# A change to a kernel

A Trainium2 kernel in raw Bass. Each change is traced through the code before it is run; then its result is given, and at the end why.

## The inputs

From the reference program:

~~~python
D_MODEL = 1024
BATCH = 1
SEQ = 256
DEPTH = 2
CONV_WIDTH = 512
CONV_HEADS = 8
CONV_HEAD_DIM = CONV_WIDTH // CONV_HEADS
CONV_K = 3
GMLP_WIDTH = 512
GMLP_HEADS = 4
GMLP_HEAD_DIM = GMLP_WIDTH // GMLP_HEADS
CHUNK = 128
MIX_WIDTH = CONV_WIDTH + GMLP_WIDTH
IN_PROJ_WIDTH = 3 * CONV_WIDTH + 2 * GMLP_WIDTH
D_FF_DENSE = 2816
N_EXPERTS = 8
TOP_K = 2
D_FF_EXPERT = 3584
N_DENSE = (DEPTH + 1) // 2
N_MOE = DEPTH // 2
ALPHA = (2 * DEPTH) ** 0.25
BETA = (8 * DEPTH) ** -0.25
LN_EPS = 1e-5
RMS_EPS = 1e-6
kernel_name = "hybrid_conv_sgu_moe_deepnorm"
_drawn_inputs = setup_inputs
def setup_inputs(seed: int = 0) -> dict:
    key = jax.random.key(seed)
    ks = jax.random.split(key, 24)
    n = jax.random.normal
    f32 = jnp.float32
    return {
        "x": n(ks[0], (BATCH, SEQ, D_MODEL), f32),
        "w_in": n(ks[1], (DEPTH, D_MODEL, IN_PROJ_WIDTH), f32) * D_MODEL ** -0.5,
        "conv_w": n(ks[2], (DEPTH, CONV_K, CONV_WIDTH), f32) * CONV_K ** -0.5,
        "v_g": 1.0 + 0.01 * n(ks[3], (DEPTH, GMLP_WIDTH), f32),
        "v_b": 0.01 * n(ks[4], (DEPTH, GMLP_WIDTH), f32),
        "w_s": n(ks[5], (DEPTH, GMLP_HEADS, CHUNK, CHUNK), f32) * CHUNK ** -0.5,
        "b_s": 1.0 + 0.01 * n(ks[6], (DEPTH, GMLP_HEADS, CHUNK), f32),
        "out_g": 1.0 + 0.01 * n(ks[7], (DEPTH, MIX_WIDTH), f32),
        "w_out": n(ks[8], (DEPTH, MIX_WIDTH, D_MODEL), f32) * (BETA * MIX_WIDTH ** -0.5),
        "ln1_g": 1.0 + 0.01 * n(ks[9], (DEPTH, D_MODEL), f32),
        "ln1_b": 0.01 * n(ks[10], (DEPTH, D_MODEL), f32),
        "ln2_g": 1.0 + 0.01 * n(ks[11], (DEPTH, D_MODEL), f32),
        "ln2_b": 0.01 * n(ks[12], (DEPTH, D_MODEL), f32),
        "w_gate": n(ks[13], (N_DENSE, D_MODEL, D_FF_DENSE), f32) * D_MODEL ** -0.5,
        "w_up": n(ks[14], (N_DENSE, D_MODEL, D_FF_DENSE), f32) * D_MODEL ** -0.5,
        "w_down": n(ks[15], (N_DENSE, D_FF_DENSE, D_MODEL), f32) * (BETA * D_FF_DENSE ** -0.5),
        "w_router": n(ks[16], (N_MOE, D_MODEL, N_EXPERTS), f32) * D_MODEL ** -0.5,
        "we_gate": n(ks[17], (N_MOE, N_EXPERTS, D_MODEL, D_FF_EXPERT), f32) * D_MODEL ** -0.5,
        "we_up": n(ks[18], (N_MOE, N_EXPERTS, D_MODEL, D_FF_EXPERT), f32) * D_MODEL ** -0.5,
        "we_down": n(ks[19], (N_MOE, N_EXPERTS, D_FF_EXPERT, D_MODEL), f32) * (BETA * D_FF_EXPERT ** -0.5),
    }
def setup_inputs(seed=0):
    import zlib
    import numpy as np
    out = dict(_drawn_inputs(seed))
    spreads = {}
    factors = {'v_g': 8.0,
     'v_b': 8.0,
     'b_s': 8.0,
     'out_g': 8.0,
     'ln1_g': 3.076,
     'ln1_b': 2.963,
     'ln2_g': 3.458,
     'ln2_b': 3.134}
    for name, (base, spread) in spreads.items():
        noise = np.random.default_rng([zlib.crc32(name.encode()), seed]).standard_normal(out[name].shape)
        drawn = base * np.exp(spread * noise) if base else spread * noise
        out[name] = __import__('jax').numpy.asarray(drawn.astype(out[name].dtype))
    for name, factor in factors.items():
        out[name] = (out[name] * factor).astype(out[name].dtype)
    return out
~~~

## The kernel

This version passes the check below. Parts that the changes do not touch are left out, as marked.

~~~python
import concourse.bass as bass
from concourse import mybir
from contextlib import ExitStack
P = 128
BANK = 512
DEPTH = 2
ALPHA = (2 * DEPTH) ** 0.25
LN_EPS = 1e-5
RMS_EPS = 1e-6
TINY = 2.0 ** -126
TOP_K = 2
def hybrid_trunk_kernel(nc, x_in, w_in, conv_w, v_g, v_b, w_s, b_s, out_g, w_out, ln1_g, ln1_b, ln2_g, ln2_b,
# ... lines 13 to 20 left out
    _, TOK, D = x_in.shape
# ... lines 22 to 28 left out
    E = we_gate.shape[1]
    FF_D = w_gate.shape[2]
    FF_E = we_gate.shape[3]
# ... lines 32 to 35 left out
    HALF = 2 * P
    COL = 512
    MIX = 2 * 5 + 4
# ... lines 39 to 41 left out
    QUARTERS = 4
    WIDE = FF_E // QUARTERS
    PART = WIDE // 2
    BLOCKS = WIDE // P
    N_UNITS = E * QUARTERS
    U_PIECES = 12
    LIGHTS = 4
    HEAVIES = E - LIGHTS
    OTHERS = E - 1
    FEW = P // 2
    MOE_PIECES = U_PIECES * N_UNITS
    DENSE_AT = MIX
    MIX1_AT = DENSE_AT + 3 * GROUPS
    MOE_AT = MIX1_AT + MIX
    assert FF_D % HALF == 0 and FF_E % COL == 0 and BLOCKS == 7 and PART <= BANK
# ... lines 57 to 63 left out
    ORDER = "HHH" + "LH" * 12 + "H" + "L" * QUARTERS
    assert ORDER.count("H") == HEAVIES * QUARTERS and ORDER.count("L") == LIGHTS * QUARTERS
    def light(i):
        return ORDER[i] == "L"
    def number(i):
        return ORDER[:i + 1].count(ORDER[i])
    def expert_step(i):
        return divmod(number(i) - 1, QUARTERS)
    def units(kind, k):
        return [i for i in range(N_UNITS) if ORDER[i] == kind and expert_step(i)[0] == k]
    def rank(kind, k):
        return k if kind == "L" else LIGHTS + k - 1
    def first_row(kind, k):
        return k * P if kind == "H" else HEAVIES * P + k * FEW
    LAST_ONE = ("L", LIGHTS - 1)
    FETCHED = (("L", 0), ("H", 1), ("L", 1), ("H", 2), ("L", 2), ("H", 3), LAST_ONE)
    VISITS = ((2, 0), (3, 1), (8, 2), (10, 3), (13, 4), (16, 5), (20, 6))
    KEPT = sorted([ek for ek in FETCHED if ek != LAST_ONE] + [("H", 0)], key=lambda ek: units(*ek)[-1])
    SUM_AT = (1, 4, 5, 6)
    PICK_AT = 7
    def visit_at(i):
        return next((j for j, v in enumerate(VISITS) if v[0] == i), None)
    def visits_before(f):
        return next(j for j, v in enumerate(VISITS) if v[1] == f)
    def fetch_at(i):
# ... lines 89 to 106 stand in the diff
            return ctx.enter_context(nc.sbuf_tensor(name, shape, dt))
        def sem(name):
            return ctx.enter_context(nc.semaphore(name))
        raw = sb("raw", [P, RING, PIECE])
        w_hi = sb("w_hi", [P, PARTS, PIECE], f32r)
        w_lo = sb("w_lo", [P, PARTS, PIECE], f32r)
        x = sb("x", [P, NT, D])
# ... lines 114 to 117 left out
        ln_rows = sb("ln_rows", [P, 2, D])
# ... lines 119 to 122 left out
        before = sb("before", [P, P], f32r)
# ... lines 124 to 134 left out
        token_of = numbers[:, 8:8 + OTHERS]
        expert_of = numbers[:, 24:24 + OTHERS]
# ... lines 137 to 144 left out
        hT_hi = sb("hT_hi", [P, WIDE], f32r)
        hT_lo = sb("hT_lo", [P, WIDE], f32r)
        h_e = sb("h_e", [P, WIDE])
# ... lines 148 to 151 left out
        ys_rows = sb("ys_rows", [P, D])
        more_rows = sb("more_rows", [P, D])
        slot_rows = nc.dram_tensor("slot_rows", [HEAVIES * P + (LIGHTS - 1) * FEW, D], f32, kind="Internal").ap()
        token_rows = nc.dram_tensor("token_rows", [TOK, D], f32, kind="Internal").ap()
# ... lines 156 to 222 left out
        key = ranking[:, 0:E]
# ... lines 224 to 244 left out
        turn = ctx.enter_context(nc.psum_tensor("turn", [P, 4, BANK], f32))
# ... lines 246 to 262 left out
        hi_done, split_done, piece_used = sem("hi_done"), sem("split_done"), sem("piece_used")
# ... lines 264 to 296 left out
        tokens_written, tokens_summed, tokens_known, tokens_loaded = (
            sem(n) for n in ("tokens_written", "tokens_summed", "tokens_known", "tokens_loaded"))
        slots_written, slots_read = sem("slots_written"), sem("slots_read")
        e_silu, e_h, e_hT, e_hT_hi, e_hT_lo, ys_kept, ys_written, scattered, acc_added = (
            sem(n) for n in ("e_silu", "e_h", "e_hT", "e_hT_hi", "e_hT_lo", "ys_kept", "ys_written", "scattered",
                             "acc_added"))
        rows_chosen, rows_loaded = sem("rows_chosen"), [sem(f"rows_loaded{k}") for k in range(TOP_K)]
# ... lines 304 to 342 left out
        def _(sp):
            def load(p, src):
                if p >= RING:
                    sp.wait_ge(*split_of(p - RING))
                dst = raw[:, p % RING, 0:filled(p)].rearrange("p (k f) -> p k f", k=src.shape[1])
                sp.dma_start(dst, src).then_inc(slot_filled[p % RING], 16)
# ... lines 349 to 352 left out
            def rows(w, r0):
                return w[r0:r0 + HALF, :].rearrange("(j p) d -> p j d", p=P)
            def mixer(at, l, between):
                for i, c0 in enumerate((3 * CW + GW, CW, 2 * CW, 0, 3 * CW)):
                    for half in range(2):
                        if i:
                            load(at + 2 * i + half, columns(w_in[l], c0 + half * HALF))
                        elif l:
                            load(at + half, half_rows(w_in[l], half, c0, GW))
                    between(i)
                for i in range(4):
                    load(at + 10 + i, rows(w_out[l], i * HALF))
            def small_inputs(i):
                if i == 2:
                    sp.dma_start(ws_raw, w_s.rearrange("l h t s -> t (l h) s")).then_inc(ws_loaded, 16)
                if i == 1:
                    for j, a in enumerate((v_g, v_b)):
                        sp.dma_start(v_rows[:, j, :], a[0].partition_broadcast(P)).then_inc(vrows_loaded, 16)
                if i == 3:
                    sp.dma_start(bs_rows[:], b_s.partition_broadcast(P)).then_inc(bs_loaded, 16)
                if i == 4:
                    for j, a in enumerate((ln1_g, ln1_b)):
                        sp.dma_start(ln_rows[:, j, :], a[0].partition_broadcast(P)).then_inc(ln_loaded, 16)
                    sp.dma_start(wr[:], w_router[0].rearrange("(k p) e -> p k e", p=P)).then_inc(wr_loaded, 16)
            def load_x(n):
                for half in range(2):
                    cols = slice(half * BANK, (half + 1) * BANK)
                    sp.dma_start(x[:, n, cols], x_in[0, n * P:(n + 1) * P, cols]).then_inc(x_loaded[n][half], 16)
            def load_first(p):
                src = columns(w_in[0], 3 * CW + GW + p * HALF)
                dst = raw[:, p, :].rearrange("p (k f) -> p k f", k=KD)
                for c, (piece, k0, k1) in enumerate(FIRST):
                    if piece == p:
                        sp.dma_start(dst[:, k0:k1, :], src[:, k0:k1, :]).then_inc(first_filled[c], 16)
# ... lines 387 to 391 left out
            for half in range(2):
                p = DENSE_AT + half
                sp.wait_ge(*split_of(p - RING))
                dst = raw[:, p % RING, :].rearrange("p (k i f) -> p k i f", k=KD // 2, i=2)
                for i, w in enumerate((w_gate, w_up)):
                    sp.dma_start(dst[:, :, i, :], half_rows(w[0], half, 0, HALF)).then_inc(slot_filled[p % RING], 16)
            for j in range(1, GROUPS):
                load(dense_gate(j), columns(w_gate[0], j * HALF))
                load(dense_up(j), columns(w_up[0], j * HALF))
                load(dense_down(j - 1), rows(w_down[0], (j - 1) * HALF))
            load(dense_down(GROUPS - 1), rows(w_down[0], (GROUPS - 1) * HALF))
            mixer(MIX1_AT, 1, lambda i: None)
            def expert_rows(w, kind, k):
                if (kind, k) == ("H", 0):
                    return w[0, 0].rearrange("(k p) f -> p k f", p=P)
                return w[0, ds(ranked_expert[rank(kind, k)], 1)].rearrange("o (k p) f -> p (o k) f", p=P)
            def expert_part(w, kind, k, r0, n):
# ... lines 409 to 430 stand in the diff
            sp.wait_ge(out_written, 16 * len(OUT_PARTS))
        @block.gpsimd
        def _(pool):
# ... lines 434 to 462 left out
            def layer_norm(number, following):
# ... lines 464 to 466 left out
                for i, a in enumerate(following):
                    pool.dma_start(ln_rows[:, i, :], a.partition_broadcast(P)).then_inc(ln_reloaded, 16)
            for l in range(DEPTH):
# ... lines 470 to 473 left out
                if l == 0:
                    pool.wait_ge(v_ready, NT)
                    for i, a in enumerate((v_g, v_b)):
# ... lines 477 to 482 left out
            def write_rows(j):
                kind, k = KEPT[j]
                r0 = first_row(kind, k)
                pool.wait_ge(ys_kept, j + 1)
                count = FEW if kind == "L" else P
                pool.dma_start(slot_rows[r0:r0 + count, :], ys_rows[0:count, :]).then_inc(ys_written, 16)
            def fetch_tokens(f):
                pool.wait_ge(tokens_known, f // 2 + 1)
# ... lines 491 to 507 left out
            for j, (n, k) in enumerate(ROWS):
                if n:
                    pool.wait_ge(acc_added, added(j - TOP_K + 1))
# ... lines 511 to 515 left out
        def _(act):
            r0 = 0
            for src in (conv_w.rearrange("l k (c p) -> (l k c) p", p=P),
# ... lines 519 to 521 left out
                act.dma_start(chan_rows[r0:r0 + n, :], src).then_inc(chan_loaded, 16)
                r0 += n
            def split_hi(p):
                act.wait_ge(slot_filled[p % RING], 16 * fills(p))
                if p >= PARTS:
                    act.wait_ge(piece_used, upto(p - PARTS))
                nc.scalar.copy(w_hi[:, p % PARTS, 0:filled(p)], raw[:, p % RING, 0:filled(p)]).then_inc(hi_done, 1)
            def splits(first, last):
                for p in range(first, last + 1):
                    split_hi(p)
            def used(p):
                act.wait_ge(piece_used, upto(p))
# ... lines 534 to 546 left out
            def row_variance(number, n, to=squared):
# ... lines 548 to 552 left out
                nc.scalar.activation(var_eps[:, 2 + n:3 + n], squares[:, n:n + 1], ACT.Identity, bias=eps_ln,
                                     scale=1.0 / D).then_inc(ln_var, 1)
# ... lines 555 to 564 left out
            for l in range(DEPTH):
# ... lines 566 to 630 left out
                splits(at + 14, at + 15)
                if l == 0:
# ... lines 633 to 635 left out
                    split_hi(DENSE_AT + 2)
                    round_tile(1, 1)
                    split_hi(DENSE_AT + 3)
                    nc.scalar.preload_act_table(ACT.Silu)
                    for j in range(GROUPS):
                        p = DENSE_AT + 3 * j + 3
                        if j == 0:
                            used(dense_up(0))
                            nc.scalar.activation(silu_buf[:, 0], accp[:, 0:2, 0:HALF], ACT.Silu).then_inc(silu_ready, 1)
                            split_hi(p + 1)
# ... lines 646 to 648 left out
                            split_hi(p + 2)
                            continue
                        used(dense_gate(j))
                        nc.scalar.copy(gate_rest, turn[:, 0:2, HALF:BANK]).then_inc(gate_copied, 1)
                        split_hi(p)
                        act.wait_ge(gate_summed, j)
                        nc.scalar.activation(silu_buf[:, j % 2], silu_buf[:, j % 2], ACT.Silu).then_inc(silu_ready, 1)
                        if j < GROUPS - 1:
                            used(dense_up(j))
                            nc.scalar.copy(up_rest, turn[:, 2:4, HALF:BANK]).then_inc(up_copied, 1)
                            split_hi(p + 1)
                        act.wait_ge(h_whole, j + 1)
                        nc.scalar.copy(h_hi[:, j % 2], h_buf[:, j % 2]).then_inc(h_hi_ready, 1)
                        split_hi(p + 2 if j < GROUPS - 1 else p + 1)
# ... lines 663 to 665 left out
                    split_hi(MIX1_AT + 2)
                    round_tile(2, 1)
                    split_hi(MIX1_AT + 3)
                    nc.scalar.preload_act_table(ACT.Gelu)
            for n in range(NT):
# ... lines 671 to 675 left out
                if n:
                    split_hi(MOE_AT + 2)
                act.wait_ge(ln_norm, transposed(2, n, 1))
                nc.scalar.copy(x_hi[:, n, :], x[:, n, :]).then_inc(x_hi_ready, 1)
            split_hi(MOE_AT + 3)
            nc.scalar.preload_act_table(ACT.Exp)
            for b in range(2):
                act.wait_ge(gathered, b + 1)
                nc.scalar.copy(xg_hi[0][:, 4 * b:4 * b + 4, :], slots_lo[:, 4 * b:4 * b + 4, :]).then_inc(xg_hi_ready, 1)
            act.wait_ge(gap_ready, 1)
# ... lines 686 to 698 stand in the diff
                nc.scalar.copy(hT_hi[:], hT_bank).then_inc(e_hT_hi, 1)
            def silu_few(i):
                act.wait_ge(e_hT, i + 1)
                nc.scalar.activation(gateT_few, gateT_bank, ACT.Silu).then_inc(few_silu, 1)
            def round_few(i):
                act.wait_ge(few_h, number(i))
                nc.scalar.copy(hT_packed[:, :, 0:FEW], hT_few.rearrange("p (b t) -> p b t", t=FEW)).then_inc(e_hT_hi, 1)
            def round_last_h():
                silu_few(N_UNITS - 1)
# ... lines 708 to 718 stand in the diff
                    nc.scalar.copy(ys_rows[0:FEW, :], few_sum[FEW:P, :]).then_inc(few_y_low, 1)
                else:
                    nc.scalar.copy(ys_rows[:], y_sum).then_inc(ys_kept, 1)
# ... lines 722 to 724 left out
            def round_tokens(j):
                _, f = VISITS[j]
                kind, k = FETCHED[f]
                act.wait_ge(xg_turned, j + 1)
                if kind == "L":
# ... lines 730 to 733 left out
            def scale_tokens(n):
                act.wait_ge(x_lo_ready, NT + 1)
                act.wait_ge(tokens_written, 16 * NT)
                nc.scalar.activation(x[:, n, :], x[:, n, :], ACT.Copy, scale=ALPHA).then_inc(acc_added, 1)
            def leave_turned(i):
                if visit_at(i) is not None:
                    round_tokens(visit_at(i))
# ... lines 741 to 771 stand in the diff
                    act.wait_ge(half_summed, c + 1)
                    nc.scalar.copy(ys_hi[:, cols], last_sum(cols)).then_inc(last_ys_hi, 1)
            def finish_variances():
                act.wait_ge(*split_of(MOE_AT + MOE_PIECES - 1))
                for n in range(NT):
                    row_variance(3, n, raw[:, 0, 0:D])
            def overflow(e):
                def load(j, src):
                    if j >= 2:
                        act.wait_ge(over_split, over_piece(e, j - 2))
                    act.dma_start(raw[:, j % 2, :].rearrange("p (k f) -> p k f", k=src.shape[1]),
                                  src).then_inc(over_loaded, 16)
# ... lines 784 to 788 left out
                wg, wu = (w[0, ds(e, 1)].rearrange("o (k p) f -> p (o k) f", p=P) for w in (we_gate, we_up))
# ... lines 790 to 793 left out
                for s in range(STEPS):
                    for i, w in enumerate((wg, wu)):
                        for half in range(2):
                            load(6 * s + 2 * i + half,
# ... lines 798 to 803 left out
                    for half in range(2):
                        r0 = (2 * s + half) * HALF
                        load(6 * s + 4 + half, we_down[0, ds(e, 1), r0:r0 + HALF].rearrange("o (p j) d -> p (o j) d", j=2))
# ... lines 807 to 816 left out
            fullest = act.value_load(most_i, min_val=0, max_val=TOK)
# ... lines 818 to 820 left out
            with act.Else():
                finish_rounding()
                act.wait_ge(*split_of(MOE_AT + MOE_PIECES - 1))
# ... lines 824 to 829 left out
        def _(dve):
# ... lines 831 to 837 left out
            def split_lo(p):
                dve.wait_ge(hi_done, p - 1)
                n = filled(p)
                rest_of(w_lo[:, p % PARTS, 0:n], raw[:, p % RING, 0:n], w_hi[:, p % PARTS, 0:n]).then_inc(split_done, 1)
            def splits(first, last):
                for p in range(first, last + 1):
                    split_lo(p)
            def used(p):
                dve.wait_ge(piece_used, upto(p))
# ... lines 847 to 862 left out
            def negative_mean(n):
                nc.vector.tensor_scalar(neg_mean[:, n:n + 1], row_sums[:, 2 * n:2 * n + 1],
                                        row_sums[:, 2 * n + 1:2 * n + 2], -1.0 / D, ALU.add, ALU.mult).then_inc(row_mean, 1)
# ... lines 866 to 1140 left out
            low_rows(0, slice(0, D))
            low_rows(1, slice(0, BANK))
            low_rows(1, slice(BANK, D))
# ... lines 1144 to 1152 left out
            splits(MOE_AT + 2, MOE_AT + 3)
            dve.wait_ge(gap_exp, 1)
            step(nc.vector.tensor_scalar_add(den, exp_gap, 1.0))
            step(nc.vector.reciprocal(g_first, den))
            step(nc.vector.tensor_tensor(g_second, exp_gap, g_first, ALU.mult))
            nc.vector.tensor_tensor(combine, first_oh, bcast(g_first), ALU.mult)
            step(nc.vector.tensor_tensor(tmp_e, second_oh, bcast(g_second), ALU.mult))
# ... lines 1160 to 1166 stand in the diff
                rest_of(hT_lo[:], hT_bank, hT_hi[:]).then_inc(e_hT_lo, 1)
            def times_few(i):
                dve.wait_ge(few_silu, number(i))
                nc.vector.tensor_tensor(hT_few, upT_bank, gateT_few, ALU.mult).then_inc(few_h, 1)
            def rest_of_few(i):
                dve.wait_ge(e_hT_hi, i + 1)
                rest_of(hT_packed[:, :, FEW:P], hT_few.rearrange("p (b t) -> p b t", t=FEW),
                        hT_packed[:, :, 0:FEW]).then_inc(e_hT_lo, 1)
            def rest_of_last_h():
                times_few(N_UNITS - 1)
                for half, (b0, b1) in enumerate(H_HALVES):
                    dve.wait_ge(e_hT_hi, N_UNITS + half)
                    rest_of(hT_packed[:, b0:b1, FEW:P], hT_few_blocks[:, b0:b1, :],
                            hT_packed[:, b0:b1, 0:FEW]).then_inc(e_hT_lo, 1)
# ... lines 1181 to 1186 left out
            def rank_experts():
                dve.wait_ge(pos_done, 2)
                nc.vector.tensor_tensor(fold[:], ident[:, 0:FEW], ident[:, FEW:P], ALU.add)
                step(nc.vector.scalar_tensor_tensor(out=key, in0=slot_iota[:, 0:E], scalar=1.0 / 16, in1=accp[:, 3, 0:E],
                                                    op0=ALU.mult, op1=ALU.add))
                keys = key[:, 1:E]
                step(nc.vector.tensor_tensor(below, keys.unsqueeze(1).to_broadcast([P, OTHERS, OTHERS]),
                                             keys.unsqueeze(2).to_broadcast([P, OTHERS, OTHERS]), ALU.is_lt))
                step(nc.vector.tensor_reduce(ranks, below, X, ALU.add))
                ordinals = slot_iota[:, 0:OTHERS]
                step(nc.vector.tensor_tensor(at_rank, ranks.unsqueeze(1).to_broadcast([P, OTHERS, OTHERS]),
                                             ordinals.unsqueeze(2).to_broadcast([P, OTHERS, OTHERS]), ALU.is_equal))
                for n in range(NT):
                    last = nc.vector.tensor_tensor(ranked[:, n], at_rank, slot_of[:, n, 1:E].unsqueeze(1).to_broadcast(
                        [P, OTHERS, OTHERS]), ALU.mult)
# ... lines 1202 to 1204 left out
                step(nc.vector.tensor_tensor(below, at_rank, slot_iota[:, 1:E].unsqueeze(1).to_broadcast(
                    [P, OTHERS, OTHERS]), ALU.mult))
                step(nc.vector.tensor_reduce(expert_at, below, X, ALU.add))
                nc.vector.tensor_copy(expert_of, expert_at)
            def usable_choices():
                for a, first in ((is_light, 0.0), (block_at, 0.0), (not_last, 1.0)):
                    nc.vector.memset(a[:, 0:1], first)
# ... lines 1212 to 1219 left out
                nc.vector.scalar_tensor_tensor(out=wide_count, in0=is_light, scalar=float(FEW), in1=key,
# ... lines 1221 to 1240 left out
            def rows_and_weights(k):
                chosen_k = (first_oh, second_oh)[k]
                for source, to in ((usable_rows, row_of), (usable_gates, weight_of)):
                    step(nc.vector.tensor_tensor(usable_tmp, source, chosen_k, ALU.mult))
                    step(nc.vector.tensor_reduce(to.rearrange("p (n k) -> p n k", k=TOP_K)[:, :, k], usable_tmp, X,
                                                 ALU.add))
            def rest_of_tokens(j):
                _, f = VISITS[j]
                kind, k = FETCHED[f]
                dve.wait_ge(xg_rounded, j + 1)
                if kind == "L":
                    few = xg_few[k % 2]
                    rest_of(few[:, :, FEW:P], tokens_bank[:, 0:KD * FEW].rearrange("p (k t) -> p k t", t=FEW),
                            few[:, :, 0:FEW]).then_inc(xg_done, 1)
                else:
                    rest_of(xg_lo[k % 2], tokens_bank.rearrange("p (k t) -> p k t", t=P), xg_hi[k % 2]).then_inc(xg_done, 1)
            def know_tokens(j):
                n = len(FETCHED[2 * j:2 * j + 2])
                dve.wait_ge(tokens_summed, j + 1)
                nc.vector.tensor_copy(token_of[:, 2 * j:2 * j + n],
                                      sums_bank[:, 0:2 * n:2]).then_inc(tokens_known, 1)
            def add_rows(j):
                n, k = ROWS[j]
                dve.wait_ge(acc_added, added(j))
                dve.wait_ge(rows_loaded[k], 16 * (n + 1))
                nc.vector.scalar_tensor_tensor(out=x[:, n, :], in0=(ys_rows, more_rows)[k][:], scalar=weight_of[:, j:j + 1],
                                               in1=x[:, n, :], op0=ALU.mult, op1=ALU.add).then_inc(acc_added, 1)
            def after_up(i):
                if i == 0:
                    rank_experts()
                if i in SUM_AT:
                    know_tokens(SUM_AT.index(i))
                    if SUM_AT.index(i) + 1 < len(SUM_AT):
                        choose(SUM_AT.index(i) + 1)
                if i == 1:
                    usable_choices()
                if i in (2, 3):
# ... lines 1278 to 1309 stand in the diff
                def rest_of_sums(c):
                    cols = LAST[c]
                    dve.wait_ge(last_ys_hi, c + 1)
# ... lines 1313 to 1334 left out
            def finish_rows():
                dve.wait_ge(ln_reloaded, 32 * 3)
                dve.wait_ge(e_hT, N_UNITS)
# ... lines 1338 to 1347 left out
            def overflow(e):
# ... lines 1349 to 1367 left out
                for j, (n, half) in enumerate(SCATTER):
# ... lines 1369 to 1397 left out
        def _(pe):
            def split(p):
                pe.wait_ge(*split_of(p))
                return w_hi[:, p % PARTS, :], w_lo[:, p % PARTS, :]
# ... lines 1402 to 1425 left out
            def tile_products(p, build, to, first_done=None):
# ... lines 1427 to 1442 left out
                def lo_by_hi(n):
                    for k in range(KD):
# ... lines 1445 to 1448 left out
                        if n and k == KD // 2 - 1:
                            last.then_inc(piece_used, 1)
# ... lines 1451 to 1460 left out
                hi_by_lo(1, 1).then_inc(piece_used, 1)
            def first_columns(p, n, to, before_last=None):
                tile = slice(n * P, (n + 1) * P)
                wh, wl = [a[:, p, :].rearrange("p (k f) -> p k f", k=KD) for a in (w_hi, w_lo)]
# ... lines 1465 to 1482 left out
            def two_blocks(p, to):
                wh, wl = split_columns(p)
# ... lines 1485 to 1489 left out
                last.then_inc(piece_used, 1)
            def two_wide_blocks(p, to):
                wh, wl = split_columns(p)
                for b in range(2):
                    at = slice(b * P, (b + 1) * P)
                    whole, first = to[:, b, :], to[:, b, 0:TOK]
# ... lines 1496 to 1501 left out
                last.then_inc(piece_used, 1)
# ... lines 1503 to 1513 left out
            def two_rows(p, left, first, between=None):
# ... lines 1515 to 1520 left out
                last.then_inc(piece_used, 1)
            def last_rows(pieces, build):
                for n in range(NT):
                    for i, (p, left, ready) in enumerate(pieces):
# ... lines 1525 to 1532 left out
                        if n:
                            last.then_inc(piece_used, 1)
# ... lines 1535 to 1541 left out
            for half in range(2):
                for n in range(NT):
                    last = first_columns(half, n, accp[:, n, half * HALF:(half + 1) * HALF],
                                         (lambda: transpose_x(0, 1)) if half == 0 and n == 0 else None)
                    if n:
                        last.then_inc(piece_used, 1)
# ... lines 1548 to 1681 left out
            def fold_few(i):
                for to, a in ((gateT_bank, silu_e[:, i % 2, :]), (upT_bank, h_e[:])):
                    for b in range(BLOCKS):
# ... lines 1685 to 1687 left out
            def turn_h(i):
                if light(i):
                    pe.wait_ge(few_copied, 2 * number(i))
                    fold_few(i).then_inc(e_hT, 1)
                else:
                    pe.wait_ge(e_h, number(i))
                    transpose_h(hT_bank, h_e[:]).then_inc(e_hT, 1)
            def half_step(to, half, xg, w):
                wh, wl = [a.rearrange("p (k f) -> p k f", k=KD // 2) for a in w]
                for kk in range(KD // 2):
                    k = half * (KD // 2) + kk
                    last = product(to, [a[:, k, :] for a in xg], (wh[:, kk, :], wl[:, kk, :]), k == 0, k == KD - 1)
                return last
            def few_down_pair(pair, w, first, last_one):
                wh, wl = [a[:, 0:len(blocks_of(pair)) * D].rearrange("p (j d) -> p j d", d=D) for a in w]
                for j, block in enumerate(blocks_of(pair)):
                    for c in range(2):
                        cols = slice(c * BANK, (c + 1) * BANK)
                        nc.tensor.matmul(accp[:, 2 + c, :], hT_packed[:, block, :], wh[:, j, cols],
                                         start=(first and block == 0), stop=False)
                        last = nc.tensor.matmul(accp[:, 2 + c, :], hT_packed[:, block, :], wl[:, j, cols], start=False,
                                                stop=(last_one and block == BLOCKS - 1))
                return last
            def down_pair(pair, w, first, last_one):
                wh, wl = [a[:, 0:len(blocks_of(pair)) * D].rearrange("p (j d) -> p j d", d=D) for a in w]
                for j, block in enumerate(blocks_of(pair)):
                    at = slice(block * P, (block + 1) * P)
                    for c in range(2):
                        cols = slice(c * BANK, (c + 1) * BANK)
                        last = product(accp[:, c, :], [a[:, at] for a in (hT_hi, hT_lo)],
                                       (wh[:, j, cols], wl[:, j, cols]), first and block == 0,
                                       last_one and block == BLOCKS - 1)
                return last
            def half_down(half, w, first, last_one):
                wh, wl = [a.rearrange("p (j d) -> p j d", j=2) for a in w]
                for j in range(2):
                    at = (2 * half + j) * P
                    for c in range(2):
                        cols = slice(c * BANK, (c + 1) * BANK)
                        last = product(accp[:, c, :], [a[:, at:at + P] for a in (hT_hi, hT_lo)],
                                       (wh[:, j, cols], wl[:, j, cols]), first and j == 0, last_one and j == 1)
                return last
            def scatter(e, j, to):
                n, half = SCATTER[j]
                cols = slice(half * BANK, (half + 1) * BANK)
                for i, part in enumerate((over_ys_hi, over_ys_lo)):
                    last = nc.tensor.matmul(to, pickT[:, e % 2, n * P:(n + 1) * P], part[:, cols], start=(i == 0), stop=(i == 1))
                return last
            def wide_rows(w):
                return [a[:, 0:2 * WIDE].rearrange("p (k c f) -> p k c f", k=2, c=2) for a in w]
# ... lines 1738 to 1744 stand in the diff
                        if kind == "L":
                            few = xg_few[e % 2][:, k, :]
                            nc.tensor.matmul(to[:, c, :], few, wh[:, kk, c, :], start=(k == 0), stop=False)
                            last = nc.tensor.matmul(to[:, c, :], few, wl[:, kk, c, :], start=False, stop=(k == KD - 1))
                        else:
# ... lines 1750 to 1765 stand in the diff
                        pe.wait_ge(last_ys, 2)
                    for block in range(BLOCKS):
                        if c == 2 and block == 4:
                            last_scatter(1)
                        pe.wait_ge(e_hT_lo, N_UNITS + block // 4)
                        wh, wl = [a[:, 0:filled(first + block // 2)].rearrange("p (j d) -> p j d", d=D)
                                  for a in split(first + block // 2)]
                        at = slice(block * P, (block + 1) * P)
                        nc.tensor.matmul(last_sum(cols), hT_hi[:, at], wh[:, block % 2, cols], start=False, stop=False,
                                         skip_group_check=c == 2)
                        last = nc.tensor.matmul(last_sum(cols), hT_hi[:, at], wl[:, block % 2, cols], start=False,
                                                stop=(block == BLOCKS - 1), skip_group_check=c == 2)
                    last.then_inc(half_summed, 1)
            def last_scatter(c):
# ... lines 1780 to 1784 left out
                for n in range(NT):
                    for part in (ys_hi, ys_lo):
                        last = nc.tensor.matmul(last_bank(n, cols), pickT[:, 1, n * P:(n + 1) * P], part[:, cols],
                                                start=(part is ys_hi), stop=(part is ys_lo))
# ... lines 1789 to 1796 left out
            def turn_tokens(j):
                _, f = VISITS[j]
                pe.wait_ge(tokens_loaded, 16 * (f + 1))
                count = FEW if FETCHED[f][0] == "L" else P
# ... lines 1801 to 1804 left out
            def gate_left(i):
                if light(i):
# ... lines 1807 to 1809 left out
            def turned_left(i):
                if light(i):
                    pe.wait_ge(few_h, number(i))
                else:
                    pe.wait_ge(e_hT_lo, i + 1)
            def before_gate(i):
                if visit_at(i - 1) is not None:
                    pe.wait_ge(xg_done, visit_at(i - 1) + 1)
                if i - 1 == PICK_AT:
                    pe.wait_ge(slots_read, 1)
            def amid_up(i):
                gate_left(i)
                if i in SUM_AT:
                    sum_tokens(SUM_AT.index(i))
                if visit_at(i) is not None:
                    turn_tokens(visit_at(i))
                if i == PICK_AT:
                    transpose_pick(picks_bank, 0).then_inc(slots_written, 1)
            def first_gate():
                w = [wide_rows([a[:, (MOE_AT + pair) % PARTS, :] for a in (w_hi, w_lo)]) for pair in range(4)]
                for k in range(KD):
                    if k % 4 == 0:
                        pe.wait_ge(xg_hi_ready, k // 4 + 1)
                    if k % 2 == 0:
                        pe.wait_ge(hi_done, MOE_AT + k // 2 - 1)
# ... lines 1835 to 1837 left out
                for k in range(KD):
                    if k % 2 == 0:
                        pe.wait_ge(*split_of(MOE_AT + k // 2))
# ... lines 1841 to 1843 left out
                for k in range(KD):
# ... lines 1845 to 1849 left out
                    if k % 2:
                        last.then_inc(piece_used, 1)
# ... lines 1852 to 1870 left out
            for i in range(N_UNITS):
                if i == 0:
                    first_gate()
                else:
                    before_gate(i)
                    for pair in range(4):
                        if pair == 1:
# ... lines 1878 to 1889 stand in the diff
                pe.wait_ge(over_pick, e + 1)
                gather(x_hi, slots_hi, 0, KD, 0)
                gather(x_lo, slots_lo, 0, KD, 0)
# ... lines 1893 to 1911 left out
            fullest = pe.value_load(most_i, min_val=0, max_val=TOK)
# ... lines 1913 to 1917 left out
_INS = ["x", "w_in", "conv_w", "v_g", "v_b", "w_s", "b_s", "out_g", "w_out", "ln1_g", "ln1_b", "ln2_g", "ln2_b",
        "w_gate", "w_up", "w_down", "w_router", "we_gate", "we_up", "we_down"]
def kernel(**inputs):
# ... lines 1921 to 1925 left out
    for name in _INS:
        a = np.ascontiguousarray(inputs[name])
        arrays[f"in_{name}"] = a
        args.append(nc.dram_tensor(f"in_{name}", a.shape, mybir.dt.from_np(a.dtype), kind="ExternalInput").ap())
    shape = arrays["in_x"].shape
    out = nc.dram_tensor("out_x", shape, mybir.dt.float32, kind="ExternalOutput").ap()
# ... lines 1932 to 1934 left out
~~~

## The check

Each version is built for the chip and then run in the instruction-level simulator with its race detector on. The run must end, and the outputs must be finite and agree with the reference within bounds. A version can fail by a data race, a semaphore race, a deadlock, NaN or inf, wrong values, a read of memory that it has not written, or a refusal by the build. The simulator fills memory that was never written with NaN and refuses most reads of bytes that still belong to an earlier tile.

## Change 1, to the kernel above

~~~diff
--- before.py
+++ after.py
@@ -89,18 +89,30 @@
         return next((f for f in range(OTHERS) if i == (VISITS[visits_before(f) - 1][0] if f else 0)), None)
     def kept_at(i):
         return next((j for j, ek in enumerate(KEPT) if units(*ek)[-1] + 2 == i), None)
-    def step_at(i):
-        return MOE_AT + (U_PIECES * i - 4 if i else 0)
-    def step_down(i):
-        return step_at(i + 1) + 8 if i < N_UNITS - 1 else MOE_AT + MOE_PIECES - 4
+    def mixed(i):
+        return "uuuu" if i == 0 else "uuuudddd" if i == N_UNITS - 1 else "ududduud"
+    PLACE = {}
+    for unit in range(N_UNITS):
+        for which in ["gate"] * 4 + [{"u": "up", "d": "down"}[c] for c in mixed(unit)]:
+            of = unit - (which == "down")
+            PLACE[which, of, sum((which, of, j) in PLACE for j in range(4))] = MOE_AT + len(PLACE)
+    for pair in range(4):
+        PLACE["down", N_UNITS - 1, pair] = MOE_AT + len(PLACE)
+    IN_ORDER = sorted(PLACE, key=PLACE.get)
+    assert len(PLACE) == MOE_PIECES
+    def gate_piece(i, pair):
+        return PLACE["gate", i, pair]
+    def up_piece(i, pair):
+        return PLACE["up", i, pair]
+    def down_piece(i, pair):
+        return PLACE["down", i, pair]
     def blocks_of(half):
         return range(2 * half, min(2 * half + 2, BLOCKS))
     def filled(p):
-        q = p - MOE_AT
-        if q < 0:
+        if p < MOE_AT:
             return PIECE
-        at = q + U_PIECES - MOE_PIECES if q >= MOE_PIECES - 4 else (q - 8) % U_PIECES if q >= 8 else q
-        return 2 * WIDE if at < 8 else len(blocks_of(at - 8)) * D
+        which, _, pair = IN_ORDER[p - MOE_AT]
+        return len(blocks_of(pair)) * D if which == "down" else 2 * WIDE
     ctx = ExitStack()
     with ctx:
         def sb(name, shape, dt=f32):
@@ -409,22 +421,19 @@
                 if (kind, k) == ("H", 0):
                     return w[0, 0, r0:r0 + n * P].rearrange("(p j) d -> p j d", j=n)
                 return w[0, ds(ranked_expert[rank(kind, k)], 1), r0:r0 + n * P].rearrange("o (p j) d -> p (o j) d", j=n)
-            for i in range(N_UNITS + 1):
-                if i < N_UNITS:
-                    k, s = expert_step(i)
-                    if i == ORDER.index("L"):
-                        sp.wait_ge(tokens_known, 1)
-                        ranked_expert = [sp.value_load(expert_of[0:1, q:q + 1], min_val=1, max_val=E - 1)
-                                         for q in range(OTHERS)]
-                    for j, w in enumerate((we_gate, we_up)):
-                        for pair in range(4):
-                            load(step_at(i) + 4 * j + pair,
-                                 expert_rows(w, ORDER[i], k)[:, 2 * pair:2 * pair + 2, s * WIDE:(s + 1) * WIDE])
-                if i:
-                    k, s = expert_step(i - 1)
-                    for pair in range(4):
-                        r0 = (BLOCKS * s + 2 * pair) * P
-                        load(step_down(i - 1) + pair, expert_part(we_down, ORDER[i - 1], k, r0, len(blocks_of(pair))))
+            for which, i, pair in IN_ORDER:
+                k, s = expert_step(i)
+                if (which, i, pair) == ("gate", ORDER.index("L"), 0):
+                    sp.wait_ge(tokens_known, 1)
+                    ranked_expert = [sp.value_load(expert_of[0:1, q:q + 1], min_val=1, max_val=E - 1)
+                                     for q in range(OTHERS)]
+                if which == "down":
+                    r0 = (BLOCKS * s + 2 * pair) * P
+                    load(down_piece(i, pair), expert_part(we_down, ORDER[i], k, r0, len(blocks_of(pair))))
+                else:
+                    w = we_gate if which == "gate" else we_up
+                    load(PLACE[which, i, pair],
+                         expert_rows(w, ORDER[i], k)[:, 2 * pair:2 * pair + 2, s * WIDE:(s + 1) * WIDE])
             for i, (n, cols) in enumerate(OUT_PARTS):
                 sp.wait_ge(out_ready, i + 1)
                 sp.dma_start(out[0, n * P:(n + 1) * P, cols], x[:, n, cols]).then_inc(out_written, 16)
@@ -686,13 +695,13 @@
             nc.scalar.activation(exp_gap, gap, ACT.Exp).then_inc(gap_exp, 1)
             nc.scalar.preload_act_table(ACT.Silu)
             def leave_gate(i):
-                used(step_at(i) + 3)
+                used(gate_piece(i, 3))
                 if light(i):
                     nc.scalar.copy(parts(silu_e[:, i % 2, :]), gate_banks).then_inc(few_copied, 1)
                 else:
                     nc.scalar.activation(parts(silu_e[:, i % 2, :]), gate_banks, ACT.Silu).then_inc(e_silu, 1)
             def leave_up(i):
-                used(step_at(i) + 7)
+                used(up_piece(i, 3))
                 nc.scalar.copy(parts(h_e[:]), up_banks).then_inc(few_copied, 1)
             def round_h(i):
                 act.wait_ge(e_hT, i + 1)
@@ -708,11 +717,11 @@
                 act.wait_ge(few_h, number(N_UNITS - 1))
                 for half, (b0, b1) in enumerate(H_HALVES):
                     if half:
-                        used(step_down(N_UNITS - 2) + 3)
+                        used(down_piece(N_UNITS - 2, 3))
                     nc.scalar.copy(hT_packed[:, b0:b1, 0:FEW], hT_few_blocks[:, b0:b1, :]).then_inc(e_hT_hi, 1)
             def keep_ys(j):
                 kind, k = KEPT[j]
-                used(step_down(units(kind, k)[-1]) + 1)
+                used(down_piece(units(kind, k)[-1], 3))
                 if j:
                     act.wait_ge(ys_written, 16 * j)
                 if kind == "L":
@@ -741,31 +750,30 @@
                 if i == PICK_AT:
                     copy_pick()
             for i in range(N_UNITS):
-                b = step_at(i)
+                b = gate_piece(i, 3) + 1
+                ahead = up_piece(i, 3) + 3
                 if i and light(i - 1):
+                    split_hi(b)
                     silu_few(i - 1)
-                elif i:
-                    round_h(i - 1)
-                splits(b + 4, b + 5)
-                if i and light(i - 1):
+                    split_hi(b + 1)
                     round_few(i - 1)
+                else:
+                    if i:
+                        round_h(i - 1)
+                    splits(b, b + 1)
+                split_hi(b + 2)
                 if kept_at(i) is not None:
                     keep_ys(kept_at(i))
-                split_hi(b + 6)
                 leave_gate(i)
-                if i == 0:
-                    splits(b + 7, b + 11)
-                    continue
-                splits(b + 7, b + 10)
+                if i in (1, 2):
+                    scale_tokens(i - 1)
+                splits(b + 3, ahead)
                 if light(i):
                     leave_up(i)
-                if i in (1, 2):
-                    scale_tokens(i - 1)
                 leave_turned(i)
-                splits(b + 11, b + 14)
                 if i < N_UNITS - 1:
-                    split_hi(b + 15)
-            split_hi(MOE_AT + MOE_PIECES - 1)
+                    splits(ahead + 1, gate_piece(i + 1, 3))
+            splits(up_piece(N_UNITS - 1, 3) + 4, MOE_AT + MOE_PIECES - 1)
             round_last_h()
             def finish_rounding():
                 for c, cols in enumerate(LAST):
@@ -1160,7 +1168,7 @@
             step(nc.vector.tensor_tensor(combine, combine, tmp_e, ALU.add))
             def times_up(i):
                 dve.wait_ge(e_silu, number(i))
-                used(step_at(i) + 7)
+                used(up_piece(i, 3))
                 nc.vector.tensor_tensor(parts(h_e[:]), up_banks, parts(silu_e[:, i % 2, :]), ALU.mult).then_inc(e_h, 1)
             def rest_of_h(i):
                 dve.wait_ge(e_hT_hi, i + 1)
@@ -1278,32 +1286,36 @@
                     rows_and_weights(i - 2)
                 if i == 3:
                     nc.vector.tensor_copy(rows_of, row_of).then_inc(rows_chosen, 1)
-                if i in (N_UNITS - 3, N_UNITS - 2):
-                    for k in range(TOP_K):
-                        add_rows(TOP_K * (i - (N_UNITS - 3)) + k)
+                if i == N_UNITS - 2:
+                    add_rows(0)
+                    add_rows(1)
             for i in range(N_UNITS):
-                b = step_at(i)
+                b = gate_piece(i, 3) + 1
+                ahead = up_piece(i, 3) + 3
                 if i and light(i - 1):
+                    split_lo(b)
                     times_few(i - 1)
-                elif i:
-                    rest_of_h(i - 1)
-                splits(b + 4, b + 5)
+                    split_lo(b + 1)
+                    rest_of_few(i - 1)
+                else:
+                    if i:
+                        rest_of_h(i - 1)
+                    splits(b, b + 1)
+                split_lo(b + 2)
                 if kept_at(i) is not None and KEPT[kept_at(i)][0] == "L":
                     fold_ys(kept_at(i))
-                if i and light(i - 1):
-                    rest_of_few(i - 1)
-                splits(b + 6, b + 10)
+                if i == N_UNITS - 1:
+                    add_rows(2)
+                    add_rows(3)
+                splits(b + 3, ahead)
                 if not light(i):
                     times_up(i)
                 after_up(i)
                 if visit_at(i) is not None:
                     rest_of_tokens(visit_at(i))
-                split_lo(b + 11)
-                if i:
-                    splits(b + 12, b + 14)
-                    if i < N_UNITS - 1:
-                        split_lo(b + 15)
-            split_lo(MOE_AT + MOE_PIECES - 1)
+                if i < N_UNITS - 1:
+                    splits(ahead + 1, gate_piece(i + 1, 3))
+            splits(up_piece(N_UNITS - 1, 3) + 4, MOE_AT + MOE_PIECES - 1)
             rest_of_last_h()
             def finish_experts(means):
                 dve.wait_ge(acc_added, added(ALL_ROWS))
@@ -1738,7 +1750,7 @@
             def rows_pair(i, which, pair):
                 kind, (e, _) = ORDER[i], expert_step(i)
                 to = (gate_banks, up_banks)[which]
-                wh, wl = wide_rows(split(step_at(i) + 4 * which + pair))
+                wh, wl = wide_rows(split((up_piece if which else gate_piece)(i, pair)))
                 for kk in range(2):
                     k = 2 * pair + kk
                     for c in range(2):
@@ -1750,16 +1762,14 @@
                             last = product(to[:, c, :], (xg_hi[e % 2][:, k, :], xg_lo[e % 2][:, k, :]),
                                            (wh[:, kk, c, :], wl[:, kk, c, :]), k == 0, k == KD - 1)
                 last.then_inc(piece_used, 1)
-            def down(i):
+            def down(i, pair):
                 _, s = expert_step(i)
-                pe.wait_ge(e_hT_lo, i + 1)
-                for pair in range(4):
-                    if pair == 2 and i == N_UNITS - 2:
-                        turn_h(N_UNITS - 1)
-                    add = few_down_pair if light(i) else down_pair
-                    add(pair, split(step_down(i) + pair), s == 0, s == QUARTERS - 1).then_inc(piece_used, 1)
+                if pair == 0:
+                    pe.wait_ge(e_hT_lo, i + 1)
+                add = few_down_pair if light(i) else down_pair
+                add(pair, split(down_piece(i, pair)), s == 0, s == QUARTERS - 1).then_inc(piece_used, 1)
             def last_down():
-                first = step_down(N_UNITS - 1)
+                first = down_piece(N_UNITS - 1, 0)
                 for c, cols in enumerate(LAST):
                     if c == 2:
                         last_scatter(0)
@@ -1878,12 +1888,17 @@
                             turn_h(i - 1)
                         rows_pair(i, 0, pair)
                     turned_left(i - 1)
-                for pair in range(4):
-                    if pair == 2 and i:
-                        amid_up(i)
-                    rows_pair(i, 1, pair)
-                if i:
-                    down(i - 1)
+                pairs = {"u": 0, "d": 0}
+                for c in mixed(i):
+                    if c == "u":
+                        if pairs[c] == 2 and i:
+                            amid_up(i)
+                        rows_pair(i, 1, pairs[c])
+                    else:
+                        if pairs[c] == 2 and i == N_UNITS - 1:
+                            turn_h(i)
+                        down(i - 1, pairs[c])
+                    pairs[c] += 1
             last_down()
             last_scatter(2)
             def overflow(e):
~~~

### Trace

1. Hunks in order.
- Piece numbering: `PLACE`, `IN_ORDER`, `gate_piece`, `up_piece`, `down_piece` and a new `filled` replace `step_at`/`step_down`.
- SP: loads follow `IN_ORDER`; the `tokens_known` wait stays at the first light unit.
- ACT: `used(...)` indices in `leave_gate`, `leave_up`, `round_last_h`, `keep_ys`; the unit loop splits up to `ahead` before `leave_up` and `leave_turned`.
- DVE: `times_up` index, `add_rows` placement, and the unit loop splitting up to `ahead` before `times_up` and `after_up`.
- PE: `rows_pair` index, `down(i, pair)`, and interleaving of up and down by `mixed(i)`.

2. Numbering, with M = `MOE_AT`. Unit 0 takes gate M..M+3 and up M+4..M+7. Each later unit takes 12 and the last downs take 4: 8 + 31·12 + 4 = 384 = 12·32, so the assert holds. With `b = gate_piece(i, 3) + 1`, a middle unit has u0 b, d0 b+1, u1 b+2, d1 b+3, d2 b+4, u2 b+5, u3 b+6, d3 b+7. The gates of unit i+1 are b+8..b+11, and `ahead` = b+9.

3. Does every piece get split once, in order? Unit 0 has b = M+4 and `ahead` = M+10, then `splits(ahead + 1, gate_piece(1, 3))` is M+11. Unit 1 has b = M+12 and `ahead` = M+21, then M+22..M+23. Unit 31 ("uuuudddd") has `ahead` = b+6, and the tail begins at `up_piece(31, 3) + 4` = b+7. No gap or repeat; ACT and DVE use the same ranges.

4. Can SP block? Before gate(3,0) it waits `tokens_known` ≥ 1. DVE gives that in `after_up(1)`, after splitting to M+21 = gate(2,1). All those pieces precede gate(3,0) in `IN_ORDER`, so the wait does not starve its own producer. `expert_of` is written by `rank_experts` at unit 0, earlier on DVE.

5. Is there a cycle around a light predecessor? ACT runs `split_hi(b)`, `silu_few`, `split_hi(b + 1)`, `round_few`. DVE runs `split_lo(b)`, `times_few`, `split_lo(b + 1)`, `rest_of_few`. PE issues gate pair 0, `turn_h(i-1)`, the remaining gates, `turned_left`, u0, then d0, which waits `e_hT_lo` and piece b+1. Each wait has a producer that does not depend on the waiter. `PARTS` is left out; with four slots, splitting b+9 needs b+5 used, which PE reaches after `gate_left(i)`, and ACT runs `leave_gate` before those splits.

6. Last unit: `turn_h(31)` comes before d2 and needs `leave_up(31)`. ACT reaches that after split b+6, which at four slots needs only b+2. Down(30,3) follows, letting the tail splits finish before `round_last_h`. First-half rounding of `hT_packed` follows `few_h`, which follows `turn_h(31)`, issued after d0 and d1. The Trainium skill's TensorE page says matmuls complete in program order, so blocks 0..3 are already read. No stall here.

7. Is a down bank overwritten before `keep_ys` reads it? Light sums use `accp` 2–3 and heavy sums 0–1. H0 ends at unit 4 and is kept at unit 6 while down(5), light, runs. The next heavy down, down(6), runs in unit 7, after `gate_left(6)` and so after that ACT copy. L0 ends at 9, is kept at 11 beside heavy down(10), and down(11) comes in unit 12, whose piece split DVE makes after `fold_ys`. L2 (25, kept 27, next light down in 29) has the same spacing. The earlier downs do not reach the kept banks.

8. `add_rows(0..1)` at unit 30 and `(2..3)` at 31 come later than before and keep `acc_added(j)` order. H3 is kept at 29, ahead of both. `scale_tokens` moves earlier within units 1 and 2 and still has its own waits.

9. Which PSUM reads were ordered only by the position of a split? `times_up(i)` reads `up_banks`; the next writer of those banks, `turn_h(i)`, waits `e_h`. ACT reads the gates in `leave_gate` before the splits of b+3 onward. `rest_of_tokens` is covered by `xg_done` in `before_gate`, the pick copy by `slots_read`. `know_tokens` remains: `nc.vector.tensor_copy(token_of[...], sums_bank[:, 0:2 * n:2]).then_inc(tokens_known, 1)`.

10. Where is `sums_bank`? Its declaration is left out. `turn` and `accp` have four banks each, all eight of PSUM's banks. From unit 4 `accp` carries light sums in 2–3 and heavy sums in 0–1, so sums at units 4, 5 and 6 cannot sit there. The up banks are half accumulated at `amid_up`. `sum_tokens` is called straight after `gate_left(i)`, which frees the gate banks. The printed lines therefore place `sums_bank` in a gate bank.

11. What orders that read before unit i+1 overwrites the gate banks? Formerly gate(i+1,0) was b+12 in old numbering, and DVE split it after `after_up(i)`; PE's `split(p)` thus implied the read was over. Now for i = 1 gate(2,0) = M+20 and gate(2,1) = M+21 fall inside `splits(b + 3, ahead)`, issued before `times_up(1)` and `know_tokens(0)`.

12. Does PE have any other wait? Before gate(2,0) it runs `before_gate(2)`: `visit_at(1)` is None because visits start at unit 2, and 1 is not `PICK_AT`. `rows_pair(2, 0, 0)` waits only on piece M+20. `turn_h(1)`, with its `e_h` wait, comes after pair 0, and `e_h` precedes `know_tokens` on DVE anyway. `tokens_known` is awaited by SP for unit 3 and by the pool, not by PE here. So after up(1,3) PE runs d3 and starts gate(2,0), while DVE runs `times_up(1)` and then reads `sums_bank`: nothing orders the pair.

13. Units 4, 5 and 6 repeat it: none is in `VISITS`, so `before_gate(5..7)` waits for nothing. Even if the sums occupied only columns beyond 448 of the bank, the skill's PSUM page counts a TensorE write against a VectorE read of one bank and quadrant as a collision.

14. Weighing: numbering, split coverage, loads and down-bank reuse hold, and no deadlock appears. The lost order between `know_tokens` and the next unit's first gate matmul is present from unit 1 and on three later units. Wrong token numbers could follow, but the unordered access comes first. The residual doubt is the unseen placement of `sums_bank`. The forecast is a data race on a gate bank.

Verdict before the run: it fails with a data race (chance of passing: 22 in 100).

### Result

The version failed with a data race.

~~~text
PsumBankConflict: PSUM bank conflict (core 0): DVE READ(turn) and the earlier PE WRITE(turn) both use PSUM bank 5, partitions 0-31, and nothing orders them: the earlier instruction is PE instruction #2349 and engine DVE is only synchronized with PE instructions through #2331.
Prior Instruction I-9041 :  PE Matmult out=[dt.float32@turn_set+512:[[2048, 128], [1, 448]]] in=[dt.float32r@w_hi_set+3392:[[8192, 128], [1, 448]], dt.float32r@a_lo_set+128:[[2048, 128], [1, 128]]] start_tensor_calc=False stop_tensor_calc=False tile_size=(128, 128) tile_position=(0, 0)  update:S[piece_used]++1
Current Instruction I-5081 : DVE TensorCopy wait:S[tokens_summed]>=1 out=[dt.int32@numbers_set+8:[[88, 128], [1, 2]]] in=[dt.float32@turn_set+960:[[2048, 128], [2, 2]]]  update:S[tokens_known]++1
~~~

## Trying a fix

Steps 11 to 13 found this: `know_tokens(0)` reads columns 448 and 450 of bank 5 (`turn+960`), while the pair-0 gate matmul of unit 2 writes its columns 0 to 447. PE must await `tokens_known`; `before_gate` covers all four sums.

~~~diff
--- before.py
+++ after.py
@@ -1828,4 +1828,6 @@
                 if i - 1 == PICK_AT:
                     pe.wait_ge(slots_read, 1)
+                if i - 1 in SUM_AT:
+                    pe.wait_ge(tokens_known, SUM_AT.index(i - 1) + 1)
             def amid_up(i):
                 gate_left(i)
~~~

Each `know_tokens(j)` increments `tokens_known` once, on completion of its PSUM read, so counts 1 to 4 release the gates of units 2, 5, 6 and 7. DVE reaches these reads needing only pieces and sums already issued by PE, so no cycle appears. Only DVE raises the count. The remaining risk is a second lost order in left-out lines, since the run stopped at the first conflict. Chance of passing: 86 in 100.

The patched version passed the check.

The run confirms that the added wait closes the reported conflict; it was not run on a chip. The wait sits on the read's own increment, so it cures the fault. The early splits stay, but the gates of units 2, 5, 6 and 7 can no longer begin beside that read. The forecast's "needing only pieces and sums already issued by PE" is too narrow: `split_lo` waits `hi_done` and `times_up` waits `e_silu`, both from ACT.

## Why change 1 failed

The rule is by bank and quadrant, from the message and the Trainium skill's PSUM page, so disjoint bytes do not help.

Before the change unit 1 had b = M+8, and DVE split gate(2,0), then b+12, only after `after_up(1)`. PE's `split` wait thus implied that the read was over.

On a chip, if the accesses overlapped, the PSUM page says such a collision raises an error and mostly gives the reader wrong data. That is not run.

The trace in hindsight. The forecast was right. Steps 11 and 12 decided it, and both hold. Step 7's "same spacing" is off by its own numbers: L0 is kept one unit before the next light down (11 and 12) and L2 two (27 and 29), which only adds room. Step 10 inferred the place of `sums_bank`, whose declaration is left out, from the printed lines; the message settles it as a gate bank. Step 13's supposition about columns is close to what happened, with column 448 as the first one read. Step 5 assumed four slots, and step 9 took the place of the bank that `turn_h` writes, both on left-out declarations. Step 13's repeats at units 4, 5 and 6 are not shown by the failing run, which stopped at unit 1's read; the patched version covers all four sum units through `if i - 1 in SUM_AT`.

To carry over. When work that another engine waits for, here a weight split, is moved ahead of other work on the same engine, list each PSUM access that the old position ordered before the other engine's next use of that bank, and look for a wait, direct or through a chain, that still orders the two, by bank and quadrant rather than by bytes.
